# A change to a kernel

A Trainium2 kernel in Tile. Each change is traced through the code before it is run; then its result is given, and at the end why.

## The inputs

From the reference program:

~~~python
D_MODEL = 1024
BATCH = 1
SEQ = 512
DEPTH = 1
DEC_BATCH = 8
DEC_SEQ = 1
PAST_LEN = 4096
PAGE_SIZE = 128
RET_HEADS = 4
RET_DK = 128
RET_DV = 128
GDN_HEADS = 4
GDN_DK = 128
GDN_DV = 128
CONV_W = 4
D_FF = 2816
CHUNK = 64
ROPE_BASE = 10000.0
EPS = 1e-6
RET_QK = RET_HEADS * RET_DK
RET_V = RET_HEADS * RET_DV
GDN_QK = GDN_HEADS * GDN_DK
GDN_V = GDN_HEADS * GDN_DV
CONV_DIM = 2 * GDN_QK + GDN_V
SPLITS = (RET_QK, RET_QK, RET_V, RET_V, CONV_DIM, GDN_V, GDN_HEADS, GDN_HEADS, D_MODEL, D_MODEL)
D_IN = sum(SPLITS)
kernel_name = "hybrid_retention_gdn_macaron_step"
_drawn_inputs = setup_inputs
def setup_inputs(seed: int = 0) -> dict:
    key = jax.random.key(seed)
    ks = iter(jax.random.split(key, 40))
    f32 = jnp.float32
    L = DEPTH
    def nrm(shape, scale):
        return scale * jax.random.normal(next(ks), shape, f32)
    def gain(n):
        return 1.0 + nrm((L, n), 0.02)
    return {
        "x_prompt": nrm((BATCH, SEQ, D_MODEL), 1.0),
        "x_sample": nrm((DEC_BATCH, DEC_SEQ, D_MODEL), 1.0),
        "state_ret": nrm((L, DEC_BATCH, RET_HEADS, RET_DK, RET_DV), 0.1),
        "state_gdn": nrm((L, DEC_BATCH, GDN_HEADS, GDN_DK, GDN_DV), 0.1),
        "state_conv": nrm((L, DEC_BATCH, CONV_W - 1, CONV_DIM), 1.0),
        "ffn1_pre_g": gain(D_MODEL),
        "ffn1_post_g": gain(D_MODEL),
        "ffn1_w_gate": nrm((L, D_MODEL, D_FF), D_MODEL ** -0.5),
        "ffn1_w_up": nrm((L, D_MODEL, D_FF), D_MODEL ** -0.5),
        "ffn1_w_down": nrm((L, D_FF, D_MODEL), D_FF ** -0.5),
        "mix_pre_g": gain(D_MODEL),
        "mix_post_g": gain(D_MODEL),
        "w_in": nrm((L, D_MODEL, D_IN), D_MODEL ** -0.5),
        "ret_norm_g": gain(RET_V),
        "gdn_conv_w": nrm((L, CONV_W, CONV_DIM), CONV_W ** -0.5),
        "gdn_a_log": jnp.log(jax.random.uniform(next(ks), (L, GDN_HEADS), f32, 1.0, 16.0)),
        "gdn_dt_bias": nrm((L, GDN_HEADS), 0.5),
        "gdn_norm_g": gain(GDN_DV),
        "w_ret_branch": nrm((L, RET_V, D_MODEL), RET_V ** -0.5),
        "w_gdn_branch": nrm((L, GDN_V, D_MODEL), GDN_V ** -0.5),
        "w_out": nrm((L, D_MODEL, D_MODEL), D_MODEL ** -0.5),
        "ffn2_pre_g": gain(D_MODEL),
        "ffn2_post_g": gain(D_MODEL),
        "ffn2_w_gate": nrm((L, D_MODEL, D_FF), D_MODEL ** -0.5),
        "ffn2_w_up": nrm((L, D_MODEL, D_FF), D_MODEL ** -0.5),
        "ffn2_w_down": nrm((L, D_FF, D_MODEL), D_FF ** -0.5),
    }
def setup_inputs(seed=0):
    import zlib
    import numpy as np
    out = dict(_drawn_inputs(seed))
    spreads = {}
    factors = {'ffn1_post_g': 3.809,
     'mix_post_g': 10.763,
     'ret_norm_g': 19.582,
     'gdn_norm_g': 25.565,
     'ffn2_pre_g': 17.769,
     'ffn2_post_g': 34.286}
    for name, (base, spread) in spreads.items():
        noise = np.random.default_rng([zlib.crc32(name.encode()), seed]).standard_normal(out[name].shape)
        drawn = base * np.exp(spread * noise) if base else spread * noise
        out[name] = __import__('jax').numpy.asarray(drawn.astype(out[name].dtype))
    for name, factor in factors.items():
        out[name] = (out[name] * factor).astype(out[name].dtype)
    return out
~~~

## The kernel

This version passes the check below. Parts that the changes do not touch are left out, as marked.

~~~python
import numpy as np
import concourse.bass as bass
import concourse.tile as tile
from concourse import mybir
from contextlib import ExitStack
F32 = mybir.dt.float32
F32R = mybir.dt.float32r
AF = mybir.ActivationFunctionType
ALU = mybir.AluOpType
AX = mybir.AxisListType
PSUM = bass.MemoryType.PSUM
DRAM = bass.MemoryType.DRAM
P = 128
D = 1024
KD = D // P
SEQ = 512
DEC = 8
TOK = SEQ + DEC
FF = 2816
KF = FF // P
H = 4
NCH = SEQ // P
CONV_W = 4
PAST = 4096
EPS = 1e-6
DK_SCALE = 128 ** -0.5
HC = TOK // 2
HALVES = ((0, HC), (HC, HC))
PIECES, PW = 3, -(-HC // 3)
PIECE_AT = [i * (HC - PW) // (PIECES - 1) for i in range(PIECES)]
KH = KD // 2
PAD = CONV_W - 1
TURN = 48
WARM = 11
RAW_BUFS, SPLIT_BUFS, AHEAD = 2, 9, 2
SUM_LAG = 6
SLOTS = 68
RET_WAIT = 5
PLAIN = {1: 3, 2: 4}
SPLIT_H = (8, 21)
LEAD = 3
LATER = {
    ("begin", 0): {2: 1},
    ("decode_gdn", 0): {1: 8, 2: 2},
    ("down_operands", 0): {9: -3},
    ("down_operands", 1): {5: -1},
    ("finish_head", 1): {3: 1},
    ("finish_head", 2): {1: 2},
    ("finish_head", 3): {2: -1},
    ("finish_head", 6): {2: 1},
    ("finish_head", 7): {2: -1},
    ("first", 12): {1: 7},
    ("first", 30): {1: 2},
    ("first", 4): {1: 2},
    ("gdn_head", 0): {0: 3, 40: 5},
    ("gdn_head", 1): {0: 3, 51: 1, 52: -3},
    ("gdn_head", 2): {0: 3, 33: 5, 44: -5, 49: 2},
    ("gdn_head", 3): {0: 3},
    ("gdn_head", 4): {0: 3},
    ("gdn_head", 5): {0: 3},
    ("gdn_head", 6): {0: 3},
    ("gdn_head", 7): {0: 3},
    ("leads", 0): {0: 3},
    ("post", 0): {1: 2, 2: -1},
# ... lines 65 to 84 left out
V_RNORM, V_GNORM, V_CONV, V_ALOG, V_DT = 48, 52, 53, 101, 105
V_COLS = 109
RQ, RK, RV, RG, CQ, CK, CV, GZ, GR, GG, GAB = range(11)
STATES_FROM = (RG, 3)
def proj_order():
    order = [(GAB, 0)]
    for group in ((CK, CQ, CV), (RQ, RK, RV), (RG,), (GZ,)):
        order += [(kind, h) for h in range(H) for kind in group]
    for kind in (GR, GG):
        order += [(kind, m) for m in range(KD)]
    return order
def units():
    out = []
    for f in (1, 2):
        out += [(f"gu{f}", j, 0, 8) for j in range(LEAD if f == 1 else 0, 2 * PLAIN[f])]
        out += [("seven", f, m, i) for m, i in stream(PLAIN[f])]
        for d in range(KD):
            rest = [(f"dn{f}", d, 8, 15), (f"dn{f}", d, 15, 22)]
# ... lines 103 to 108 left out
        if f == 1:
            n = len(proj_order()) - 2 * KD
            out += [("win", i, 0, 8) for i in range(n + 2 * KD)]
            out += [("wbr", i, 0, 8) for i in range(KD)]
# ... lines 113 to 115 left out
SEVEN = ((0, "B11", 0), (2, "T3", 1), (0, "T2", 3), (2, "T4", 4), (1, "B21", 5), (0, "T1", 6), (0, "B22", 9))
def stream(first):
    at = []
    for m in range(first, KF):
        for i, (_, _, place) in enumerate(SEVEN):
            if m == KF - 1 and i == 4:
                place = 6.5
            at.append((7 * m + place, m, i))
    return [(m, i) for _, m, i in sorted(at)]
class Both:
    def __init__(self, a, b):
        self.lists, self.n = (a, b), KF - KD
    def __len__(self):
        a, b = self.lists
        return len(a) + (len(b) if len(a) == self.n else 0)
    def __getitem__(self, k):
        return self.lists[0][k] if k < self.n else self.lists[1][k - self.n]
class Kernel:
    def __init__(self, ctx, tc, a):
        self.tc, self.nc, self.a = tc, tc.nc, a
        nc = tc.nc
        pool = lambda name, **kw: ctx.enter_context(tc.tile_pool(name=name, **kw))
        self.cpool = pool("const", bufs=1)
        self.big = pool("big", bufs=SLOTS)
        self.raw = pool("raw", bufs=RAW_BUFS)
        self.whl = pool("whl", bufs=SPLIT_BUFS)
        self.wk = pool("wk", bufs=2)
        self.sm = pool("small", bufs=8)
        self.ps = pool("ps", bufs=8, space=PSUM)
        self.dram = pool("scratch", bufs=1, space=DRAM)
        self.n = 0
        self.unit_list = units()
        self.group, g, pairs = [], -1, {}
        for u in self.unit_list:
            if u[0] not in ("seven", "down7"):
                g += 1
                self.group.append(g)
                continue
            if u[0:3] not in pairs:
                g += 1
                pairs[u[0:3]] = g
            self.group.append(pairs[u[0:3]])
        self.group.append(g + 1)
        self.first_of = {}
        for j, g in enumerate(self.group):
            self.first_of.setdefault(g, j)
        self.loaded, self.begun = {}, {}
        self.split_done = {}
        self.raw_next = self.split_next = self.use_next = 0
        self.slots_used = 0
        self.freed = []
        self.sums_due = []
        self.hold_sums, self.hold_pairs = False, True
        self.rooted = False
        self.ahead = 0
        self.tasks = []
        self.spawned = {}
        self.hold = False
        self.leads = 0
        self.now = 0
    def spawn(self, gen):
        key = gen.__name__
        nth = self.spawned.get(key, 0)
        self.spawned[key] = nth + 1
        later = LATER.get((key, nth), {})
        self.tasks.append([self.now + later.get(0, 0), gen, later, 0])
    def tick(self):
        self.now += 1
        self.add_sums()
        self.prefetch()
        for t in list(self.tasks):
            if t[0] <= self.now:
                try:
                    steps = next(t[1])
# ... lines 190 to 195 left out
    def finish(self):
        while self.tasks:
            self.tick()
    def name(self, s):
        self.n += 1
        return f"{s}_{self.n}"
    def slot(self, name, shape=(P, TOK), dt=F32):
        return self.big.tile(list(shape), dt, tag="b", name=self.name(name))
    def work(self, tag, n):
        bufs = {"t": 2, "s": 2, "u": 3, "v": 1, "q": 2, "c": 1}.get(tag, 1)
        return self.wk.tile([P, n], F32, tag=tag, name=self.name(tag), bufs=bufs)
    def small(self, name, shape):
        return self.sm.tile(list(shape), F32, tag="s", name=self.name(name))
    def const(self, name, shape):
        return self.cpool.tile(list(shape), F32, name=self.name(name))
    def bank(self, name):
        return self.ps.tile([P, 512], F32, tag="p", name=self.name(name))
    def dbank(self, name, n):
        return self.bank(name)[:, 0:n]
    def load_to(self, j):
        nc, a = self.nc, self.a
        while self.raw_next < min(self.group[min(j, len(self.unit_list))] + RAW_BUFS, self.group[-1]):
            u = self.unit_list[self.first_of[self.raw_next]]
            if u[0] == "seven":
                w, m = a[f"gu{u[1]}"], u[2]
                s1, s3, a22 = self.begun.pop((u[1], m), None) or self.begin_pair(u[1], m)
                t = self.raw.tile([P, KD, P], F32, tag="raw", name=self.name("raw"))
                nc.sync.dma_start(out=t, in_=w[2 * m])
                t = [t[:, 0:KH], s3, None, a22, t[:, KH:KD], s1, None]
            elif u[0] == "down7":
                t = []
                for d in (u[2], u[2] + 1):
                    raw = self.raw.tile([P, KD, P], F32, tag="raw", name=self.name("raw"))
                    nc.sync.dma_start(out=raw, in_=a[f"dn{u[1]}"][d, :, 0:KD, :])
                    t += [raw[:, 0:KH], raw[:, KH:KD]]
            else:
                kind, m, k0, k1 = u
                t = self.raw.tile([P, k1 - k0, P], F32, tag="raw", name=self.name("raw"))
                nc.sync.dma_start(out=t, in_=a[kind][m, :, k0:k1, :])
            self.loaded[self.raw_next] = t
            self.raw_next += 1
    def begin_pair(self, f, m, lag=SUM_LAG):
        dma, w = self.nc.sync.dma_start, self.a[f"gu{f}"]
        s1, s3, a22 = (self.slot(x, (P, KH, P)) for x in ("s1", "s3", "a22"))
        dma(out=s3, in_=w[2 * m, :, 0:KH])
        dma(out=s1, in_=w[2 * m + 1, :, 0:KH])
        dma(out=a22, in_=w[2 * m + 1, :, KH:KD])
        g = self.group[self.unit_list.index(("seven", f, m, 0))]
        self.sums_due.append((self.now + lag, g, s3, w[2 * m + 1, :, 0:KH]))
        self.sums_due.append((self.now + lag, g, s1, w[2 * m + 1, :, KH:KD]))
        return s1, s3, a22
    def add_sums(self, upto=-1):
        while self.sums_due and (self.sums_due[0][0] <= self.now and not self.hold_sums or self.sums_due[0][1] <= upto):
            _, _, out, term = self.sums_due.pop(0)
            self.nc.gpsimd.dma_start(out=out, in_=term, accum_op=ALU.add)
    def cost(self, j):
        return 1 if self.unit_list[j][0] in ("seven", "down7") else 2
    def prefetch(self, force=False, most=9):
        if self.hold and not force:
            return
        free = SPLIT_BUFS + sum(1 for t in self.freed if force or t + 2 <= self.now)
        last = self.split_next + most
        while self.split_next < min(last, len(self.unit_list)):
            j = self.split_next
            seven = self.cost(j) == 1
            if self.unit_list[j][0] == "seven" and (self.hold_sums or self.hold_pairs) and not force:
                break
            ahead = 8 if seven and self.ahead else self.ahead
            ahead += j > 0 and not seven and self.unit_list[j - 1][0] == "down7"
            if j >= self.use_next + ahead or self.slots_used + self.cost(j) > free:
                break
            if self.unit_list[j][0] == "down7":
                self.split_down7(j)
            elif seven:
                self.split_seven(j)
            else:
                nk = self.unit_list[j][3] - self.unit_list[j][2]
                self.split(j, [slice(0, nk)])
            self.load_to(self.split_next)
    def started(self, j):
        self.split_next += 1
        self.slots_used += self.cost(j)
    def split(self, j, parts):
        if j not in self.split_done:
            self.load_to(j)
            nk = self.unit_list[j][3] - self.unit_list[j][2]
            self.split_done[j] = tuple(self.whl.tile([P, nk, P], F32R, tag="w", name=self.name("w" + t)) for t in ("hi", "lo"))
            self.started(j)
        t = self.loaded[self.group[j]]
        hi, lo = self.split_done[j]
        for ks in parts:
            self.nc.scalar.copy(hi[:, ks], t[:, ks])
            self.nc.vector.tensor_tensor(lo[:, ks], t[:, ks], hi[:, ks].bitcast(F32), ALU.subtract)
    def split_seven(self, j):
        nc = self.nc
        self.load_to(j)
        i = self.unit_list[j][3]
        t = self.loaded[self.group[j]]
        if i:
            self.add_sums(self.group[j])
        s2, s4 = 2, 6
        if i == s2:
            t[s2] = self.slot("s2", (P, KH, P))
            nc.vector.scalar_tensor_tensor(out=t[s2], in0=t[5], scalar=-1.0, in1=t[0], op0=ALU.mult, op1=ALU.subtract)
        w = self.whl.tile([P, 2, KH, P], F32R, tag="w", name=self.name("w7"))
        self.split_done[j] = (w[:, 0], w[:, 1])
        self.started(j)
        nc.scalar.copy(w[:, 0], t[i])
        nc.vector.tensor_tensor(w[:, 1], t[i], w[:, 0].bitcast(F32), ALU.subtract)
        if i == 4:
            t[s4] = self.slot("s4", (P, KH, P))
            nc.vector.tensor_tensor(t[s4], t[4], t[s2], ALU.subtract)
    def split_down7(self, j):
        tt = self.nc.vector.tensor_tensor
        self.load_to(j)
        i = self.unit_list[j][3]
        a11, a12, a21, a22 = self.loaded[self.group[j]]
        if i == 3:
            tt(a22, a21, a22, ALU.add)
# ... lines 315 to 318 left out
        w = self.whl.tile([P, 2, KH, P], F32R, tag="w", name=self.name("w7"))
        self.split_done[j] = (w[:, 0], w[:, 1])
        self.started(j)
        self.nc.scalar.copy(w[:, 0], src)
        tt(w[:, 1], src, w[:, 0].bitcast(F32), ALU.subtract)
    def next_unit(self):
        i = self.use_next
        self.use_next += 1
        self.prefetch()
        while i not in self.split_done:
            self.prefetch(True, 1)
        return self.split_done.pop(i)
    def release(self, n=2):
        self.freed += [self.now] * n
    def passes(self, w, k, xhl, ps, first, last, more=False):
        hi, lo = w
        xh, xl = xhl
        mm = self.nc.tensor.matmul
        mm(ps, hi[:, k, :], xh, start=first, stop=False, skip_group_check=more)
        mm(ps, hi[:, k, :], xl, start=False, stop=False, skip_group_check=more)
        mm(ps, lo[:, k, :], xh, start=False, stop=last, skip_group_check=more)
    def product(self, ws, xs, name, release=1):
        ps = [self.dbank(name, n) for _, n in HALVES]
        steps = [(w, i, k) for w, ks in ws for i, k in enumerate(ks)]
        last = len(steps) - 1
        for s, (w, i, k) in enumerate(steps):
            for hf in range(2):
                while len(xs[hf]) <= k:
                    self.tick()
                self.passes(w, i, xs[hf][k], ps[hf], s == 0, s == last)
# ... lines 349 to 378 left out
    def root(self, ps, n, scale, plus=None):
        m = self.small("ms", [P, n])
        if plus is None:
            self.nc.vector.tensor_scalar(m[0:PW], ps[0:PW, 0:n], scale, EPS, ALU.mult, ALU.add)
        else:
            self.nc.vector.scalar_tensor_tensor(out=m[0:PW], in0=ps[0:PW, 0:n], scalar=scale, in1=plus, op0=ALU.mult, op1=ALU.add)
        r = self.small("rs", [P, n])
        self.nc.gpsimd.tensor_tensor(r[0:PW], m[0:PW], self.mhalf[0:PW].to_broadcast([PW, n]), ALU.pow)
        return m, r
    def sums(self, ps, acc, n):
        for c in range(n):
            c0 = c // PIECES * HC + PIECE_AT[c % PIECES]
            self.nc.tensor.matmul(ps[0:PW, c : c + 1], acc[:, c0 : c0 + PW], self.ones[:, 0:1], start=True, stop=True)
    def spread(self, r):
        pb = self.bank("rb")
        for c, c0 in enumerate(PIECE_AT):
            self.nc.tensor.matmul(
                pb[:, c0 : c0 + PW], r[0:PW, c : c + 1].to_broadcast([PW, P]), self.ident[0:PW, 0:PW], start=True, stop=True
            )
        return pb[:, 0:HC]
    def rstd(self, acc, scale, wait, plus):
        ps = self.bank("ss")
        self.sums(ps, acc, PIECES)
        _, r = self.root(ps, PIECES, scale, plus)
        yield wait
        return self.spread(r)
    def x_tiles(self):
        return [[self.slot("x", (P, 2, HC)) for _ in range(KH)] for _ in range(2)]
    def x_of(self, k, hf):
        if self.x_whole is not None:
            return self.x_whole[k][:, hf * HC : (hf + 1) * HC]
        return self.x[hf][k // 2][:, k % 2]
    def split_x(self, k, hf, gcol):
        nc = self.nc
        c0, n = HALVES[hf]
        x = self.x_of(k, hf)
        g = self.vec[:, gcol + k : gcol + k + 1]
        t = self.slot("xhl", (P, 2, n), F32R)
        hi, lo = t[:, 0], t[:, 1]
        nc.scalar.activation(hi, x, AF.Copy, scale=g)
        nc.vector.scalar_tensor_tensor(out=lo, in0=x, scalar=g, in1=hi.bitcast(F32), op0=ALU.mult, op1=ALU.subtract)
        return hi, lo
    def square_sum(self, acc, src, hf, first, eng):
        nc = self.nc
        n = HALVES[hf][1]
        if first:
            nc.scalar.activation(acc, src, AF.Square)
        else:
            sq = self.work("s", n)
            nc.scalar.activation(sq, src, AF.Square)
            eng.tensor_tensor(acc, acc, sq, ALU.add)
    def square(self, k, hf, eng):
        c0, n = HALVES[hf]
        x, out = self.x_of(k, hf), self.sq[k][:, c0 : c0 + n]
        if eng is self.nc.scalar:
            eng.activation(out, x, AF.Square)
        else:
            eng.tensor_tensor(out, x, x, ALU.mult)
# ... lines 437 to 450 left out
    def inverse_rms(self, acc, r, plus, held=False):
        nc = self.nc
        ps = self.bank("ss")
        self.sums(ps, acc, 2 * PIECES)
        m, s = self.root(ps, 2 * PIECES, 1.0 / D)
        if plus is not None:
            nc.vector.tensor_scalar(plus[0:PW], m[0:PW], EPS, None, ALU.mult)
        self.rooted = True
        self.hold = held
        if held:
            self.hold_sums = False
        yield 4
        out = self.wk.tile([P, TOK], F32, tag="rb", name=self.name("rb"), bufs=1)
        for hf, (c0, n) in enumerate(HALVES):
            pb = self.spread(s[:, hf * PIECES : (hf + 1) * PIECES])
            if hf:
                nc.vector.tensor_copy(out[:, c0 : c0 + n], pb)
            else:
                nc.scalar.copy(out[:, c0 : c0 + n], pb)
                if held:
                    yield 1
        for hf, (c0, n) in enumerate(HALVES):
            r[hf] = out[:, c0 : c0 + n]
        self.hold_sums = False
# ... lines 475 to 478 left out
        self.hold = self.hold_sums = gnext is not None
# ... lines 480 to 515 left out
    def down_pair(self, rest, F, done, load_x):
        nc = self.nc
        tt = nc.vector.tensor_tensor
# ... lines 519 to 523 left out
        def add(z, hf, x, y):
            c = self.work("t", HC)
            tt(c, x, y, ALU.add)
            done(z, hf, c)
        for i in range(7):
# ... lines 529 to 551 left out
            elif i == 6:
                add(0, 1, v["v"], banks[r12])
    def down(self, xin, pieces, gpost, gnext, held, plus=None, plus_next=None, x_from=None, seven=None):
        nc = self.nc
        y = []
# ... lines 557 to 559 left out
        def evac(d, hf, ps):
            while len(y) <= d:
                y.append(self.slot("y"))
            c0, n = HALVES[hf]
            self.square_sum(acc[hf], ps, hf, hf not in begun, nc.vector)
            begun.add(hf)
            nc.vector.tensor_scalar(y[d][:, c0 : c0 + n], ps, gpost[:, d : d + 1], None, ALU.mult)
            if d == KD - 1:
                self.spawn(self.post(y, acc[hf], hf, gnext, xs, r, plus, plus_next))
        def job():
            ws, k = [], 0
            for cnt in pieces:
                ws.append((self.next_unit(), range(k, k + cnt)))
                k += cnt
            return ws
        def load_x():
            self.x, self.x_whole = self.x_tiles(), None
            for hf in range(2):
                for k in range(0, KD, 2):
                    nc.sync.dma_start(out=self.x[hf][k // 2], in_=x_from[:, hf, k : k + 2])
        for d in range(0 if seven is None else KD, KD - held):
            if d == 2 and x_from is not None:
                load_x()
            ps = self.product(job(), xin, "dn")
            for hf in range(2):
                evac(d, hf, ps[hf])
        if seven:
            rest, first8, D = seven
            xin = [rest[hf] + [None] * KD for hf in range(2)]
            xin = [Both(rest[hf], first8[hf]) for hf in range(2)]
# ... lines 590 to 593 left out
            for d in range(1, KD - 1, 2):
                self.down_pair(rest, D, lambda z, hf, c: evac(d + z, hf, c), load_x if d == KD - 3 else None)
        self.staged([job] * held, sum(pieces), xin, "dn", lambda j, hf, ps: evac(KD - held + j, hf, ps), False)
        return xs, r
    def first_units(self, xs, name, groups):
        n = sum(len(g) for g in groups)
        ws, banks = [None] * n, [[None, None] for _ in range(n)]
        early = [self.slot("early") for _ in range(n // 2)]
        for hf, (c0, cols) in enumerate(HALVES):
            for group in groups:
                ps = {}
                for k in range(KD):
                    for j in group:
                        if ws[j] is None:
                            ws[j] = self.next_unit()
                        while len(xs[hf]) <= k:
                            self.tick()
                        if j not in ps:
                            ps[j] = self.dbank(name, cols)
                        self.passes(ws[j], k, xs[hf][k], ps[j], k == 0, k == KD - 1)
                    if len(group) > 1 or k % 2:
                        self.tick()
                for j in group:
                    banks[j][hf] = ps[j]
                    if hf:
                        self.release()
                    else:
                        banks[j][0] = early[j // 2][:, j % 2 * HC : j % 2 * HC + cols]
                        self.nc.scalar.copy(banks[j][0], ps[j])
                if hf:
                    self.leads += 1
        return banks
    def begin_pairs(self, f):
        for m in range(PLAIN[f], PLAIN[f] + 2):
            self.begun[f, m] = self.begin_pair(f, m, 24 if f == 1 and m > PLAIN[f] else SUM_LAG)
    def token_factors(self, xs, r, gcol, F, f):
        nc = self.nc
        while len(xs[1]) < KD or f == 2 and not self.rooted:
            yield 0
        if f == 2:
            self.begin_pairs(f)
        tt, stt = nc.vector.tensor_tensor, nc.vector.scalar_tensor_tensor
        for k in range(KH):
            x11, x12, x21, x22 = (self.x_of(z, hf) for z in (k, k + KH) for hf in range(2))
            g1, g2 = (self.vec[:, gcol + z : gcol + z + 1] for z in (k, k + KH))
            ta, tb = self.slot("ta", (P, 2, HC)), self.slot("tb", (P, 2, HC))
            d = self.slot("xd", (P, 2, HC))
            nc.scalar.activation(d[:, 0], x22, AF.Copy, scale=g2)
            tt(d[:, 1], x11, x12, ALU.subtract)
            stt(out=ta[:, 1], in0=x12, scalar=g1, in1=d[:, 0], op0=ALU.mult, op1=ALU.subtract)
            nc.scalar.activation(ta[:, 0], d[:, 1], AF.Copy, scale=g1)
            stt(out=tb[:, 0], in0=x11, scalar=g1, in1=ta[:, 1], op0=ALU.mult, op1=ALU.subtract)
            stt(out=tb[:, 1], in0=x21, scalar=g2, in1=tb[:, 0], op0=ALU.mult, op1=ALU.subtract)
            yield 1
            for t, names in ((ta, ("T1", "T3")), (tb, ("T2", "T4"))):
                hi, lo = self.slot("th", (P, 2, HC), F32R), self.slot("tl", (P, 2, HC), F32R)
                nc.scalar.copy(hi, t)
                tt(lo, t, hi.bitcast(F32), ALU.subtract)
                for z in range(2):
                    F[names[z]].append((hi[:, z], lo[:, z]))
            F["B11"].append(xs[0][k])
            F["B21"].append(xs[0][k + KH])
            F["B22"].append(xs[1][k + KH])
            if f == 1 and k == 1:
                while r[1] is None:
                    yield 0
                yield 2
            elif k == KH - 2:
                self.hold_pairs = False
            yield 2
        self.hold_pairs = False
    def product7(self, table, F, name, banks, i):
        b, tokens = table[i][:2]
        w = self.next_unit()
        new = banks[b] is None
        if new:
            banks[b] = self.dbank(name, HC)
        for k in range(KH):
            while len(F[tokens]) <= k:
                self.tick()
            self.passes(w, k, F[tokens][k], banks[b], new and k == 0, k == KH - 1, not new)
            if k % 2:
                self.tick()
        self.release(1)
    def ffn(self, plain, xs, r, gpre, gpost, gnext, plus, plus_next, x_from):
        nc = self.nc
        tt = nc.vector.tensor_tensor
        first8, rest = [[], []], [[], []]
        late = {}
        D = {x: [] for x in ("B11", "B21", "B22", "T1", "T3", "N", "T4")}
        F = {x: [] for x in ("B11", "B21", "B22", "T1", "T2", "T3", "T4")}
        def made(m, h):
            if SPLIT_H[0] <= m < SPLIT_H[1]:
                yield 1
                yield from split_h(h)
            else:
                late[m] = h
        def split_h(h):
            hh = self.slot("hh", (P, TOK), F32R)
            hl = self.slot("hl", (P, TOK), F32R)
            nc.scalar.copy(hh, h)
            yield 1
            tt(hl, h, hh.bitcast(F32), ALU.subtract)
            for hf, (c0, n) in enumerate(HALVES):
                rest[hf].append((hh[:, c0 : c0 + n], hl[:, c0 : c0 + n]))
        def hidden(m, pg, pu):
            h = self.slot("h")
            while r[0] is None or r[1] is None:
                yield 0
            ts = [self.work("t", HC) for _ in range(2)]
# ... lines 704 to 713 left out
        def pair(m):
# ... lines 715 to 717 left out
            def at(i):
                a, b, c = banks
                if i == 0:
                    v["p1"] = self.work("u", HC)
                    nc.scalar.copy(v["p1"], a)
                elif i == 1:
                    v["q"] = self.work("q", HC)
                    nc.scalar.copy(v["q"], c)
                elif i == 2:
                    v["u"] = self.work("u", HC)
                    nc.scalar.copy(v["u"], a)
                elif i == 3:
                    v["c21"] = self.work("c", HC)
                    tt(v["c21"], c, v["u"], ALU.subtract)
                elif i == 4:
                    t = self.work("t", HC)
                    tt(t, v["p1"], b, ALU.add)
                    tt(t, t, r[0], ALU.mult)
                    self.spawn(first(t))
                elif i == 5:
                    v["c22"] = self.work("v", HC)
                    tt(v["c22"], v["q"], a, ALU.subtract)
# ... lines 740 to 743 left out
            def first(t):
                yield 1
                s = self.work("s", HC)
                nc.scalar.activation(s, t, AF.Silu)
                yield 1
                tt(h[:, 0:HC], v["c21"], s, ALU.mult)
            def second(t):
                yield 1
                s = self.work("s", HC)
                nc.scalar.activation(s, t, AF.Silu)
                yield 1
                tt(h[:, HC:TOK], v["c22"], s, ALU.mult)
                yield from made(m, h)
# ... lines 757 to 762 left out
            def up(j, hf, ps):
                half[hf] = ps
                if hf:
                    self.spawn(hidden(1, lead[2], half))
# ... lines 767 to 770 left out
            def leads():
                for j in range(0, len(lead), 2):
                    yield from hidden(j // 2, *lead[j : j + 2])
# ... lines 774 to 791 left out
        def parts(src, name):
            t = self.slot(name, (P, 2, HC), F32R)
            nc.scalar.copy(t[:, 0], src)
            tt(t[:, 1], src, t[:, 0].bitcast(F32), ALU.subtract)
            return t[:, 0], t[:, 1]
        def down_operands():
# ... lines 798 to 807 left out
            for k in range(KH):
# ... lines 809 to 819 left out
                for t, names in ((tb, ("N", "T4")), (ta, ("T1", "T3"))):
# ... lines 821 to 823 left out
                    for z in range(2):
                        D[names[z]].append((hi[:, z], lo[:, z]))
                    yield 1
        self.spawn(down_operands())
        return self.down(first8, (8, 7, 7), gpost, gnext, 1, plus, plus_next, x_from, (rest, first8, D))
    def run(self):
        nc, a = self.nc, self.a
        c = self.cpool
        warm = c.tile([P, 1], F32, name="warm")
        nc.gpsimd.memset(warm, 0.0)
        nc.scalar.activation(warm, warm, AF.Silu)
        self.vec = c.tile([P, V_COLS], F32, name="vec")
        nc.sync.dma_start(out=self.vec, in_=a["vec"])
        self.ones = c.tile([P, P], F32, name="ones")
        nc.gpsimd.memset(self.ones, 1.0)
        self.mhalf = c.tile([P, 1], F32, name="mhalf")
        nc.gpsimd.memset(self.mhalf, -0.5)
        ps = self.bank("warm")
# ... lines 842 to 844 left out
        for k in range(KD):
            self.lead_w.append(self.slot("leadw", (P, LEAD * P)))
            nc.sync.dma_start(out=self.lead_w[k], in_=a["lead"][:, k])
            self.x_whole.append(self.slot("x"))
            nc.sync.dma_start(out=self.x_whole[k], in_=a["xk"][:, k])
        self.load_to(0)
        self.cst = c.tile([P, 3, P], F32, name="cst")
        nc.sync.dma_start(out=self.cst, in_=a["cst"])
        self.begin_pairs(1)
        self.ident, self.triu, self.negm = (self.cst[:, i, :] for i in range(3))
        self.gh = c.tile([P, 16], F32, name="gh")
# ... lines 856 to 859 left out
        self.front_plus = plus1
        xs, r = self.ffn(PLAIN[1], xs, r, V_G1PRE, self.gh[:, 0:8], V_MPRE, plus1, None, a["xT"])
        x1, x2 = (self.dram.tile([P, 2, KD, HC], F32, name=n) for n in ("x1", "x2"))
        self.spawn(self.keep(x1, xs, r))
        xs, r = self.mixer(xs, r, plus2, x1)
        self.spawn(self.keep(x2, xs, r))
        self.ffn(PLAIN[2], xs, r, V_G2PRE, self.gh[:, 8:16], None, plus2, None, x2)
        self.finish()
    def keep(self, out, xs, r):
        x = self.x
        while len(xs[1]) < KD or r[1] is None:
            yield 0
        for hf in range(2):
            for k in range(0, KD, 2):
                self.nc.sync.dma_start(out=out[:, hf, k : k + 2], in_=x[hf][k // 2])
                yield 1
    def front(self, xs, r):
        nc = self.nc
        tt, stt = nc.vector.tensor_tensor, nc.vector.scalar_tensor_tensor
        acc = None
        banks = [[self.dbank("g", HC) for _ in range(2)] for _ in range(LEAD)]
        ws = []
        def operands(k):
            x, raw = self.x_whole[k], self.lead_w[k]
            g = self.vec[:, V_G1PRE + k : V_G1PRE + k + 1]
            w = self.whl.tile([P, 2, LEAD * P], F32R, tag="w", name=self.name("wl"))
            hi, lo = self.slot("xh", (P, TOK), F32R), self.slot("xl", (P, TOK), F32R)
            nc.scalar.copy(w[:, 0], raw)
            nc.scalar.activation(hi, x, AF.Copy, scale=g)
            tt(w[:, 1], raw, w[:, 0].bitcast(F32), ALU.subtract)
            stt(out=lo, in0=x, scalar=g, in1=hi.bitcast(F32), op0=ALU.mult, op1=ALU.subtract)
            for hf, (c0, n) in enumerate(HALVES):
                xs[hf].append((hi[:, c0 : c0 + n], lo[:, c0 : c0 + n]))
            ws.append(tuple(w[:, z].rearrange("p (u m) -> p u m", m=P) for z in range(2)))
        def squares(k):
            nonlocal acc
            sq = self.slot("sq")
            nc.scalar.activation(sq, self.x_whole[k], AF.Square)
            if acc is None:
                acc = sq
            else:
                tt(acc, acc, sq, ALU.add)
        for k in range(KD):
            operands(k)
            if k:
                squares(k - 1)
        squares(KD - 1)
        self.slots_used += KD
        self.ahead = AHEAD
        def begin():
            yield 2
            yield from self.inverse_rms(acc, r, self.front_plus, True)
            yield 1
            self.hold = False
        for k in range(KD):
            for j in range(LEAD):
                for hf in range(2):
                    self.passes(ws[k], j, xs[hf][k], banks[j][hf], k == 0, k == KD - 1)
                self.tick()
            self.release(1)
            if k == KD - 3:
                self.spawn(begin())
        return banks
    def evac_r(self, out, ps, r, off=0):
        for hf, (c0, n) in enumerate(HALVES):
            self.nc.vector.tensor_tensor(out[:, off + c0 : off + c0 + n], ps[hf], r[hf], ALU.mult)
    def mixer(self, xs, r, plus_next, x_from):
        nc, a, c = self.nc, self.a, self.cpool
        sl = self.slot
        self.r = r
        self.kcol = c.tile([P, H], F32, name="kcol")
        nc.sync.dma_start(out=self.kcol, in_=a["ret_col"])
        def positions():
            self.cos = sl("cos", (P, TOK))
            self.sin = sl("sin", (P, TOK))
            nc.sync.dma_start(out=self.cos, in_=a["rope"][:, 0, :])
            nc.sync.dma_start(out=self.sin, in_=a["rope"][:, 1, :])
            self.dT = sl("dT", (P, H, P))
            nc.sync.dma_start(out=self.dT, in_=a["ret_d"])
            self.grow = sl("grow", (P, H, P))
            nc.sync.dma_start(out=self.grow, in_=a["ret_row"])
            yield 8
            for hf, (c0, n) in enumerate(HALVES):
                for t in (self.cos, self.sin):
# ... lines 944 to 948 left out
        self.cprm = c.tile([P, 12, PAD], F32, name="cprm")
        self.rdec = c.tile([P, 3, H, DEC], F32, name="rdec")
        self.rows_of = {}
        self.rdo = c.tile([P, H, DEC], F32, name="rdo")
        self.go, self.ro = [None] * H, [None] * H
        self.ohl, self.oparts, self.sgd = {}, {}, {}
        self.on_dec_r = c.tile([P, H, DEC], F32, name="on_dec_r")
        self.on_dec_g = c.tile([P, H, DEC], F32, name="on_dec_g")
# ... lines 957 to 959 left out
        tiles, gate, lead = {}, {}, []
        def project(kind, h):
# ... lines 962 to 967 left out
            if kind == GAB:
                self.spawn(self.gates(self.gate_rows(ps)))
            elif kind in (CQ, CK, CV):
                tiles[kind] = self.conv(ps, kind, h)
                if kind == CV:
                    self.spawn(self.gdn_head(h, tiles[CQ], tiles[CK], tiles[CV]))
                    if h == H - 1:
                        self.spawn(self.decode_gdn())
            elif kind in (RQ, RK):
                tiles[kind] = self.rope(ps, kind, h)
            elif kind == RV:
                v = sl("rv", (P, TOK))
                self.evac_r(v, ps, r)
                nc.gpsimd.tensor_copy(self.rdec[:, 2, h, :], v[:, SEQ:TOK])
                self.spawn(self.ret_head(h, tiles[RQ], tiles[RK], v))
                if h == H - 1:
                    self.spawn(self.ret_rows_out())
            elif kind in (RG, GZ):
                s = sl("sg", (P, TOK))
                self.evac_r(s, ps, r)
# ... lines 988 to 994 left out
                def tanh():
                    yield 2
                    nc.scalar.activation(t, t, AF.Tanh, scale=0.5)
                self.spawn(tanh())
        lead += self.first_units(xs, "p", ((0, 1), (2, 3)))
        while r[0] is None or r[1] is None:
            self.tick()
        for kind, h in proj_order()[: -2 * KD]:
# ... lines 1003 to 1005 left out
        def heads(out):
            while any((out, h) not in self.oparts for h in range(H)) or out not in self.dec_done:
                yield 0
            yield from self.finish_decode(out)
            done.add(out)
# ... lines 1011 to 1054 left out
    def tr(self, out, in_):
        p = in_.shape[0]
        self.nc.tensor.transpose(out, in_, self.ident[0:p, 0:p])
    def gate_rows(self, ps):
        rows = self.slot("rows", (P, TOK))
        for hf, (c0, n) in enumerate(HALVES):
            self.nc.vector.tensor_tensor(rows[0:8, c0 : c0 + n], ps[hf][0:8], self.r[hf][0:8], ALU.mult)
        return rows
    def gates(self, rows):
# ... lines 1064 to 1069 left out
        ga = c.tile([P, 5, H], F32, name="ga")
        gb = c.tile([P, 5, H], F32, name="gb")
# ... lines 1072 to 1094 left out
        g = c.tile([P, 5, H], F32, name="gg")
# ... lines 1096 to 1099 left out
        beta = c.tile([P, 5, H], F32, name="beta")
# ... lines 1101 to 1114 left out
        self.gcol = c.tile([P, NCH, H], F32, name="gcol")
        nc.vector.tensor_copy(self.gcol, pc[:, 0:16])
        self.dgb = c.tile([P, 2, H, DEC], F32, name="dgb")
        nc.scalar.activation(self.dgb[:, 0], pc[:, 16:48], AF.Exp)
        nc.vector.tensor_copy(self.dgb[:, 1], pc[:, 48:80])
        self.neg_eg = c.tile([P, NCH, H], F32, name="neg_eg")
        nc.scalar.activation(self.neg_eg, self.gcol, AF.Exp)
        nc.vector.tensor_scalar(self.neg_eg, self.neg_eg, -1.0, None, ALU.mult)
        self.ekd = c.tile([P, NCH, H], F32, name="ekd")
# ... lines 1124 to 1167 left out
    def silu_later(self, t):
        yield 5
        self.nc.scalar.activation(t, t, AF.Silu)
    def rope(self, ps, kind, h):
        nc = self.nc
        out = self.slot("rp", (P, TOK))
        for hf, (c0, n) in enumerate(HALVES):
            t = self.work("u", n)
            o = out[:, c0 : c0 + n]
            nc.vector.tensor_tensor(o, ps[hf], self.cos[:, c0 : c0 + n], ALU.mult)
            nc.vector.tensor_tensor(t[0:64], ps[hf][64:128], self.sin[0:64, c0 : c0 + n], ALU.mult)
            nc.vector.tensor_tensor(t[64:128], ps[hf][0:64], self.sin[64:128, c0 : c0 + n], ALU.mult)
            nc.vector.tensor_tensor(o, o, t, ALU.add)
        nc.gpsimd.tensor_copy(self.rdec[:, 0 if kind == RQ else 1, h, :], out[:, SEQ:TOK])
        return out
    def bc(self, col):
        return col.unsqueeze(2).to_broadcast([P, NCH, P])
    def transposed(self, src):
        pt = self.bank("tr")
        for i in range(NCH):
            self.tr(pt[:, i * P : (i + 1) * P], src[:, i * P : (i + 1) * P])
        return pt
# ... lines 1190 to 1213 left out
        ps = self.bank("pu")
# ... lines 1215 to 1245 left out
    def gdn_head(self, h, q, k, v):
# ... lines 1247 to 1270 left out
        tt = nc.vector.tensor_tensor
# ... lines 1272 to 1283 left out
        AT = sl("AT", (P, NCH, P))
# ... lines 1285 to 1308 left out
        TT = out[0]
# ... lines 1310 to 1314 left out
        U = AT
        S = sl("S", (P, NCH, P))
# ... lines 1317 to 1358 left out
    def inverse(self, AT, out, eng):
        nc, a = self.nc, self.a
        sl = self.slot
        NB = P // 32
        s1 = self.dram.tile([NB, NCH, 32, 32], F32, tag="s1", name=self.name("s1"), bufs=2)
# ... lines 1364 to 1367 left out
        L = [sl("L", (P, 16, 32)) for _ in range(2)]
# ... lines 1369 to 1387 left out
        s2 = self.dram.tile([NB, NCH, 32, 32], F32, tag="s2", name=self.name("s2"), bufs=2)
# ... lines 1389 to 1394 left out
        TT = sl("TT", (P, NCH, P))
# ... lines 1396 to 1439 left out
    def finish_head(self, kind, h, sg):
# ... lines 1441 to 1443 left out
        sgd = self.cpool.tile([P, DEC], F32, name=self.name("sgd"))
# ... lines 1445 to 1452 left out
        hi = self.slot("oh", (P, TOK), F32R)
        lo = self.slot("ol", (P, TOK), F32R)
# ... lines 1455 to 1462 left out
    def column_sums(self, src, n):
        ps = self.bank("cs")
        self.nc.tensor.matmul(ps[:, 0:n], self.ones, src, start=True, stop=True)
        return ps[:, 0:n]
    def rsqrt(self, src, n, scale, name, out):
        nc = self.nc
        ps = self.bank("cs")
# ... lines 1470 to 1479 left out
    def row_scratch(self, cols, n, name):
        nc = self.nc
        rows = self.slot(name, (n, P))
        pt = self.bank("tr64")
        self.tr(pt[0:n, 0:P], cols)
        nc.vector.tensor_copy(rows, pt[0:n, 0:P])
        yield 10
        d = self.dram.tile([n * P], F32, name=self.name(name))
        nc.sync.dma_start(out=d.rearrange("(r e) -> r e", e=P), in_=rows)
        yield 6
        return d
    def state_tile(self, src, h, b0, rows):
        nc = self.nc
        s = self.slot("sd", (P, 4, P))
        nc.sync.dma_start(out=s, in_=src[:, h, b0 : b0 + 4, :])
        out = [s]
        for r0 in rows[1:]:
            t = self.slot("rb", (P, 4, P))
            nc.sync.dma_start(
                out=t.rearrange("p b e -> p (b e)"), in_=rows[0][r0 * P : (r0 + 4) * P].unsqueeze(0).to_broadcast([P, 4 * P])
            )
            out.append(t)
        return out
    def state_dot(self, out, s, rows, to):
        nc = self.nc
        nc.vector.tensor_tensor(to, s, rows, ALU.mult)
        yield 3
        for b in range(4):
            j = self.work("s", P)
            nc.scalar.activation(j, to[:, b, :], AF.Copy, accum_out=out[:, b : b + 1])
    def state_add(self, s, krow, col, out):
        for b in range(4):
            self.nc.vector.scalar_tensor_tensor(
                out=s[:, b, :], in0=krow[:, b, :], scalar=col[:, b : b + 1], in1=s[:, b, :], op0=ALU.mult, op1=ALU.add
            )
            if b % 2:
                yield 1
        self.nc.gpsimd.dma_start(out=out, in_=s)
    def ret_rows_out(self):
        nc, c = self.nc, self.cpool
        yield 1
        both = c.tile([P, 2, H, DEC], F32, name="rqk")
        nc.vector.tensor_copy(both[:, 0], self.rdec[:, 0])
        nc.vector.tensor_scalar(both[:, 1], self.rdec[:, 1], DK_SCALE, None, ALU.mult)
        yield 8
        self.rows_of[RG] = yield from self.row_scratch(both.rearrange("p t h b -> p (t h b)"), 64, "rrow")
    def decode_states(self):
# ... lines 1527 to 1530 left out
        tt = nc.vector.tensor_tensor
        o = c.tile([P, H, DEC], F32, name="gdo")
        u = c.tile([P, H, DEC], F32, name="gu")
        def tile_of(i):
            kind, src = ((RG, "sret"), (GZ, "sgdn"))[i // 8]
            i %= 8
            return self.state_tile(self.a[src], i // 2, i % 2 * 4, (self.rows_of[kind], 4 * i, 32 + 4 * i))
# ... lines 1538 to 1587 left out
    def decode_gdn(self):
# ... lines 1589 to 1595 left out
        tt = nc.vector.tensor_tensor
# ... lines 1597 to 1609 left out
        kq = c.tile([P, 2, H, DEC], F32, name="gkq")
# ... lines 1611 to 1617 left out
        on = self.on_dec_r if kind == RG else self.on_dec_g
# ... lines 1619 to 1636 left out
    def col_tiles(w):
        return w.reshape(w.shape[0] // P, P, w.shape[1] // P, P).transpose(2, 1, 0, 3)
# ... lines 1639 to 1688 left out
OUTS = {
# ... lines 1690 to 1697 left out
def kernel(**inputs):
# ... lines 1699 to 1703 left out
    for k, v in arrays.items():
        a[k] = nc.dram_tensor(f"{k}_in", v.shape, mybir.dt.from_np(v.dtype), kind="ExternalInput").ap()
    for k, s in OUTS.items():
        a[k] = nc.dram_tensor(f"{k}_out", s, F32, kind="ExternalOutput").ap()
# ... lines 1708 to 1724 left out
~~~

## The check

Each version is built for the chip and then run in the instruction-level simulator with its race detector on. The run must end, and the outputs must be finite and agree with the reference within bounds. A version can fail by a data race, a semaphore race, a deadlock, NaN or inf, wrong values, a read of memory that it has not written, or a refusal by the build. The simulator fills memory that was never written with NaN and refuses most reads of bytes that still belong to an earlier tile. Tile gives a tile its slot at its first write; tiles of one tag take their slots in the order in which the code first writes them, while other ready work may be reordered; a deadlock over slots is found when the kernel is built.

## Change 1, to the kernel above

~~~diff
--- before.py
+++ after.py
@@ -40,7 +40,7 @@
 SPLIT_H = (8, 21)
 LEAD = 3
 LATER = {
-    ("begin", 0): {2: 1},
+    ("begin", 0): {2: 2},
     ("decode_gdn", 0): {1: 8, 2: 2},
     ("down_operands", 0): {9: -3},
     ("down_operands", 1): {5: -1},
@@ -165,7 +165,7 @@
         self.slots_used = 0
         self.freed = []
         self.sums_due = []
-        self.hold_sums, self.hold_pairs = False, True
+        self.hold_sums, self.pairs_upto = False, 0
         self.rooted = False
         self.ahead = 0
         self.tasks = []
@@ -258,7 +258,7 @@
         while self.split_next < min(last, len(self.unit_list)):
             j = self.split_next
             seven = self.cost(j) == 1
-            if self.unit_list[j][0] == "seven" and (self.hold_sums or self.hold_pairs) and not force:
+            if self.unit_list[j][0] == "seven" and (self.hold_sums or j >= self.pairs_upto) and not force:
                 break
             ahead = 8 if seven and self.ahead else self.ahead
             ahead += j > 0 and not seven and self.unit_list[j - 1][0] == "down7"
@@ -654,14 +654,17 @@
             F["B11"].append(xs[0][k])
             F["B21"].append(xs[0][k + KH])
             F["B22"].append(xs[1][k + KH])
-            if f == 1 and k == 1:
+            if f == 1 and not k:
+                while not self.rooted:
+                    yield 0
+            elif f == 1 and k == 1:
                 while r[1] is None:
                     yield 0
                 yield 2
-            elif k == KH - 2:
-                self.hold_pairs = False
+            elif f == 1 and k == KH - 2:
+                self.pairs_upto = 2 * PLAIN[1] - LEAD + 2
             yield 2
-        self.hold_pairs = False
+        self.pairs_upto = len(self.unit_list)
     def product7(self, table, F, name, banks, i):
         b, tokens = table[i][:2]
         w = self.next_unit()
@@ -906,10 +909,19 @@
         squares(KD - 1)
         self.slots_used += KD
         self.ahead = AHEAD
+        self.hold = True
         def begin():
             yield 2
             yield from self.inverse_rms(acc, r, self.front_plus, True)
+            j = self.split_next
+            self.load_to(j)
+            t = self.loaded[self.group[j]]
+            hi, lo = (self.whl.tile([P, KD, P], F32R, tag="w", name=self.name("w" + z)) for z in ("hi", "lo"))
+            self.split_done[j] = (hi, lo)
+            self.started(j)
+            nc.scalar.copy(hi, t)
             yield 1
+            tt(lo, t, hi.bitcast(F32), ALU.subtract)
             self.hold = False
         for k in range(KD):
             for j in range(LEAD):
@@ -919,6 +931,7 @@
             self.release(1)
             if k == KD - 3:
                 self.spawn(begin())
+                self.prefetch(True, 1)
         return banks
     def evac_r(self, out, ps, r, off=0):
         for hf, (c0, n) in enumerate(HALVES):
~~~

### Trace

1. The diff, hunk by hunk.
- `LATER[("begin", 0)]` goes from `{2: 1}` to `{2: 2}`: one delay of `begin`, hence the emission tick of the `rb` banks.
- `hold_pairs` becomes the bound `pairs_upto`, starting at 0.
- `prefetch` holds back "seven" units with `j >= self.pairs_upto`.
- `token_factors` gains a wait on `rooted` after k=0, sets the bound at k=2 when f==1, and sets it to the list length at the end.
- `front` sets `self.hold = True`. `begin` splits one unit by hand (two `w` tiles, one scalar copy, one vector subtract), and a forced `prefetch(True, 1)` comes after k=5.

2. Unit numbers. `PLAIN[1]` is 3 and `LEAD` is 3, so `range(3, 6)` gives units 0, 1 and 2 as plain `gu1` units of 8 k-tiles. Unit 3 is the first "seven". Groups 0, 1, 2 are those plain units and group 3 is pair m=3. `load_to(0)` in `run` loads groups 0 and 1.

3. The forced prefetch. After k=5, six `release(1)` calls have run, so `free = 9 + 6 = 15` with force. `slots_used` is 8 and the cost is 2, so 10 <= 15. The limit `j >= self.use_next + ahead` reads 0 >= 2, false. `split(0, ...)` therefore runs, and `split_next` becomes 1. `load_to(1)` then loads group 2 into the raw slot of group 0. The readers of that slot, copy and subtract, were emitted just before, so the slot can be released.

4. Slots of tag `w` there. Eight front tiles were written first, unit 0 hi takes the ninth, and lo needs front tile 0. Its readers, the k=0 passes, are already emitted and wait on nothing later. No cycle arises.

5. Ticks of `begin`. Call T the tick count at the spawn. The body first runs at T+1 and yields 2. At T+3 it emits `sums` and `root`, sets `rooted`, sets `hold = True`, and yields 4. The bookkeeping in `tick` is partly left out. If entry 2 belongs to this second yield, the next step is T+9 (T+8 before). That step emits `rb` for half 0, and T+10 emits half 1, sets `r`, and enters the new code. Front has six ticks left (k=6 and 7, three each), so front ends at T+6.

6. Can `begin` meet a wrong unit? `j = self.split_next` is 1 unless something forced unit 1 or 2 first. `hold` is true from before the spawn until `begin` ends, so ordinary prefetches return. Besides the forced prefetch of step 3, which takes unit 0, only `next_unit` forces there. The first call after front takes unit 0, already in `split_done`, with no force. A second call comes only after unit 0 is used, over 8 k-steps and two halves. The lines of `staged` that tick are left out. Even at one tick per two k that is eight ticks, to T+14, after T+10. So j=1, and `self.loaded[1]` is a plain [P, 8, P] tile. The shape matches `(P, KD, P)`, and `load_to(1)` has nothing missing to load.

7. Is `lo` written before it is read? `split_done[1]` is published at T+10 while `tt(lo, ...)` is emitted at T+11. A pop between the two would let a matmul read an unwritten `lo`. By step 6 unit 1 is popped no earlier than about T+14. Between the two emissions `hold` is still true, so no other `w` tile gets its first write: the order stays hi, lo. `tt` and `nc` are locals of `front`, hence visible. Both operations are the same kinds as in `split`: ScalarE copy to F32R, then VectorE subtract with `bitcast(F32)`. All operands are in SBUF from partition 0.

8. Slot accounting. `started(1)` brings `slots_used` to 12, matching two real tiles, and eight front tiles are freed: 9 + 8 = 17. Unit 1 hi and lo replace front tiles 1 and 2, whose readers are emitted. Later, with `hold` false and `use_next` 1, unit 2 passes 2 >= 3 as false and 14 <= 17. Its split calls `load_to(2)`, so skipping the trailing load in `begin` only delays a DMA. The product releases 2 by default, matching the cost.

9. PSUM banks, where the later `rb` could close a cycle. Six banks hold front's results until `hidden`, which waits for `r`. `ss` takes the seventh and is released by `root`. If both halves of unit 0 were first written before `rb`, all eight would be held and `rb` would wait on banks that only `r` releases. The printed `up(j, hf, ps)` takes one half at a time. Interleaved halves would fill the eight at T+6, before either timing of `rb`, so that layout could not have worked at T+8 either. With half 0 over eight k at one tick per two k, half 1 opens only after tick T+10, and both `rb` banks are emitted by that tick. The margin is thin in that reading and wide with a tick per k. The body of `staged` is left out, so this is not fully closed.

10. The `rooted` wait. `while not self.rooted: yield 0` in `token_factors` depends only on `begin` at T+3, which itself waits for no token factor. The loop ends. At k=1 the wait for `r[1]` follows as before, ending after T+10. For f==2 both new branches are skipped.

11. The bound. At k=2, `pairs_upto` is 6 - 3 + 2 = 5, so units 3 and 4 may be split. At the end all may. Unit 3 has i=0, reading loaded `t[0]`, and unit 4 has i=1, reading `s3` after `add_sums(self.group[j])`. Both keep list order, and their `w` tiles reuse slots counted in `freed`. Where `product7` arrives earlier, `next_unit` forces past the bound, so nothing can wait on it for ever. For f==2 the bound already equals the list length, as `hold_pairs` was already false then. `hold_sums` still holds those units.

12. `hold` through the rest of front. Set after the operands, it is cleared by `begin` at T+11, whose resumption depends only on ticks. Accumulating DMAs from `add_sums` are not gated by `hold`. Tile orders them after the load into the same tile, which answers the DMA page's warning in the Trainium skill about an accumulate beside another access to the same bytes.

13. Weighing. The arithmetic is the same for every weight, with only emission times moved. The riskiest new access is the read of unit 1's `lo`. It is closed by `tt(lo, t, hi.bitcast(F32), ALU.subtract)` at T+11, ahead of the second `next_unit`. The remaining doubt is the bank order against `rb` in the unseen `staged`. A pass is the forecast.

Verdict before the run: it passes the check (chance of passing: 84 in 100).

### Result

The version passed the check. It also gave the right result on a Trainium2 chip.

## Why change 1 passed

A near version deadlocked:

~~~text
DeadlockException: Deadlock detected!
Tile raw_101_515 (needed by I-516, InstDMACopy from kernel.py::223) is waiting for a slot of tag 'raw' of pool 'raw' (bufs=2); all of that tag's slots are held by raw_78_301, raw_85_353.
Tile rb_94_486 (needed by I-487, InstMatmult from kernel.py::395) is waiting for a slot of tag 'p' of pool 'ps' (bufs=8); all of that tag's slots are held by g_28_156, g_29_157, g_30_158, g_31_159, g_32_160, g_33_161, u_89_447, u_93_479.
If the tiles on a line above must be live at the same time, raise bufs= for their tag or give some of them another tag.
  line 1708, in kernel: with tile.TileContext(nc) as tc, ExitStack() as ctx:
~~~

From that version to this one (the hunks that bear on the fault; 5 others are left out):

~~~diff
--- before.py
+++ after.py
@@ -41,5 +41,5 @@
 LEAD = 3
 LATER = {
-    ("begin", 0): {2: 3},
+    ("begin", 0): {2: 2},
     ("decode_gdn", 0): {1: 8, 2: 2},
     ("down_operands", 0): {9: -3},
~~~

The riskiest point is the second `pb = self.spread(...)` in `inverse_rms`. Front's six `g` banks are freed only by `hidden`, which waits until both `r[0]` and `r[1]` exist; both need the two `rb` banks. Of eight banks, two remain. If both halves of the first `u` unit hold them while an `rb` is still unwritten, nothing can free a bank.

The rule comes from the message: all slots of tag `p` (bufs=8) were held by six `g` tiles, `u_89_447` and `u_93_479`, while `rb_94_486` waited. The name counter shows which half this was. The `wk` tile `rb` and the first bank `rb` are named back to back, so 94 straight after `u_93` is the second bank. The first `rb` came earlier and was copied out; `u_93` came between the two.

`("begin", 0): {2: 3}` against `{2: 2}` decides it. Counting ticks from the spawn at T, the near version emits its banks at T+10 and T+11, this one at T+9 and T+10. Front ends at T+6, and half 0 at one tick per two k fills T+7 to T+10, so the second `u` half opens after T+10, behind this version's last `rb`. The `raw_101_515` line is likely a consequence of the same stall. The bodies of `tick` and `staged` are partly left out, but the message agrees with this count.

The trace in hindsight. The forecast was right. Step 9 decided it: it named the two free banks, the two `rb` banks and the second half that opens after T+10, and called the margin thin. Recounting gives the same: T+6 plus four ticks, against `rb` at T+9 and T+10. Steps 5, 6 and 9 rested on left-out lines of `tick` and `staged`. The near message supports their readings: `u_89` and `u_93` come one after the other, and one more tick of delay is fatal. So the doubt left open in step 9 about halves written together is settled, and the one-tick spacing is the true margin. Step 9 did not say that a one-tick delay would break the kernel.

To carry over. When a change shifts the emission tick of a step that must take PSUM banks before others can be freed, count the ticks to each bank's first write, including the last bank of that step, and compare it with the next consumer of the same tag.
